# A change to a kernel

A Trainium2 kernel in Tile for eight cores. Each change is traced through the code before it is run; then its result is given, and at the end why.

## The reference

~~~python
import jax, jax.numpy as jnp
from jax import lax
import numpy as np
D_MODEL = 1024
BATCH = 1
SEQ = 512
DEPTH = 2
CHUNK = 64
EXPAND = 2
D_INNER = EXPAND * D_MODEL
POOL_WINDOWS = (2, 4, 8, 16)
N_POOL_GROUPS = len(POOL_WINDOWS)
POOL_GROUP = D_INNER // N_POOL_GROUPS
HGRN_HEAD_DIM = 128
HGRN_HEADS = D_INNER // HGRN_HEAD_DIM
N_MIXERS = 2
N_POOL_LAYERS = (DEPTH + 1) // 2
N_HGRN_LAYERS = DEPTH // 2
EPS = 1e-6
kernel_name = "hybrid_pool_hgrn2_stream_encoder"
def rms_norm(x, g):
    xf = x.astype(jnp.float32)
    y = xf * lax.rsqrt(jnp.mean(xf * xf, axis=-1, keepdims=True) + EPS)
    return (y * g.astype(jnp.float32)).astype(x.dtype)
def multiscale_pool(v):
    T = v.shape[1]
    vf = v.astype(jnp.float32)
    cs = jnp.cumsum(vf, axis=1)
    pos = jnp.arange(T, dtype=jnp.float32)
    outs = []
    for g, w in enumerate(POOL_WINDOWS):
        lo, hi = g * POOL_GROUP, (g + 1) * POOL_GROUP
        c = cs[..., lo:hi]
        prev = jnp.pad(c[:, :-w], ((0, 0), (w, 0), (0, 0)))
        cnt = jnp.minimum(pos + 1.0, float(w))[None, :, None]
        outs.append((c - prev) / cnt - vf[..., lo:hi])
    return jnp.stack(outs, axis=2).astype(v.dtype)
def pool_mixer(h, w_in, w_grp, scale, w_out):
    B, T, _ = h.shape
    u = h @ w_in
    v, gate = jnp.split(u, 2, axis=-1)
    p = multiscale_pool(v)
    m = jnp.einsum('btgc,gcd->btgd', p, w_grp).reshape(B, T, D_INNER) * scale
    return (m * jax.nn.silu(gate)) @ w_out
def hgrn2_chunk_scan(q, k, v, b):
    _, Bn, H, C, dk = q.shape
    dv = v.shape[-1]
    causal = jnp.tril(jnp.ones((C, C), dtype=bool))
    def step(S, xs):
        qc, kc, vc, bc = xs
        diff = bc[:, :, :, None, :] - bc[:, :, None, :, :]
        diff = jnp.where(causal[None, None, :, :, None], diff, -jnp.inf)
        A = jnp.einsum('bhtd,bhsd,bhtsd->bhts', qc, kc, jnp.exp(diff))
        o = (jnp.einsum('bhts,bhsv->bhtv', A, vc)
             + jnp.einsum('bhtd,bhdv->bhtv', qc * jnp.exp(bc), S))
        b_last = bc[:, :, -1:, :]
        S = (jnp.exp(b_last[:, :, 0, :])[..., None] * S
             + jnp.einsum('bhsd,bhsv->bhdv', kc * jnp.exp(b_last - bc), vc))
        return S, o
    S0 = jnp.zeros((Bn, H, dk, dv), jnp.float32)
    _, o = lax.scan(step, S0, (q, k, v, b))
    return o
def hgrn2_mixer(h, w_in, lb, norm_g, w_out):
    B, T, _ = h.shape
    N = T // CHUNK
    u = h @ w_in
    q, fz, i, gate = jnp.split(u, 4, axis=-1)
    fz = fz.astype(jnp.float32)
    lbf = lb.astype(jnp.float32)
    log_f = jnp.logaddexp(jnp.log(lbf), jnp.log1p(-lbf) + jax.nn.log_sigmoid(fz))
    k = (1.0 - lbf) * jax.nn.sigmoid(-fz)
    def to_chunks(a):
        return a.astype(jnp.float32).reshape(B, N, CHUNK, HGRN_HEADS, HGRN_HEAD_DIM).transpose(1, 0, 3, 2, 4)
    qc, kc, vc, lfc = to_chunks(q), to_chunks(k), to_chunks(i), to_chunks(log_f)
    bc = jnp.cumsum(lfc, axis=3)
    o = hgrn2_chunk_scan(qc, kc, vc, bc)
    o = o.transpose(1, 0, 3, 2, 4).reshape(B, T, HGRN_HEADS, HGRN_HEAD_DIM)
    o = o * lax.rsqrt(jnp.mean(o * o, axis=-1, keepdims=True) + EPS)
    o = (o * norm_g.astype(jnp.float32).reshape(HGRN_HEADS, HGRN_HEAD_DIM)).reshape(B, T, D_INNER)
    o = o.astype(h.dtype)
    return (o * jax.nn.silu(gate)) @ w_out
def setup_float32(seed: int = 0) -> dict:
    key = jax.random.key(0)
    ks = jax.random.split(key, 12)
    f32 = jnp.float32
    x = jax.random.normal(ks[0], (BATCH, SEQ, D_MODEL), f32)
    norm_g = 1.0 + 0.05 * jax.random.normal(ks[1], (DEPTH, D_MODEL), f32)
    pool_w_in = jax.random.normal(ks[2], (N_POOL_LAYERS, D_MODEL, 2 * D_INNER), f32) * D_MODEL ** -0.5
    pool_w_grp = jax.random.normal(ks[3], (N_POOL_LAYERS, N_POOL_GROUPS, POOL_GROUP, POOL_GROUP), f32) * POOL_GROUP ** -0.5
    pool_scale = 1.0 + 0.1 * jax.random.normal(ks[4], (N_POOL_LAYERS, D_INNER), f32)
    pool_w_out = jax.random.normal(ks[5], (N_POOL_LAYERS, D_INNER, D_MODEL), f32) * D_INNER ** -0.5
    hgrn_w_in = jax.random.normal(ks[6], (N_HGRN_LAYERS, D_MODEL, 4 * D_INNER), f32) * D_MODEL ** -0.5
    hgrn_lower_bounds = 0.5 * jax.random.normal(ks[7], (DEPTH, D_INNER), f32)
    hgrn_norm_g = 1.0 + 0.05 * jax.random.normal(ks[8], (N_HGRN_LAYERS, D_INNER), f32)
    hgrn_w_out = jax.random.normal(ks[9], (N_HGRN_LAYERS, D_INNER, D_MODEL), f32) * D_INNER ** -0.5
    final_g = 1.0 + 0.05 * jax.random.normal(ks[10], (D_MODEL,), f32)
    return {"x": x, "norm_g": norm_g, "pool_w_in": pool_w_in, "pool_w_grp": pool_w_grp,
            "pool_scale": pool_scale, "pool_w_out": pool_w_out, "hgrn_w_in": hgrn_w_in,
            "hgrn_lower_bounds": hgrn_lower_bounds, "hgrn_norm_g": hgrn_norm_g,
            "hgrn_w_out": hgrn_w_out, "final_g": final_g}
def reference_float32(x, norm_g, pool_w_in, pool_w_grp, pool_scale, pool_w_out, hgrn_w_in,
              hgrn_lower_bounds, hgrn_norm_g, hgrn_w_out, final_g):
    p = jax.nn.softmax(hgrn_lower_bounds.astype(jnp.float32), axis=0)
    lbs = jnp.cumsum(p, axis=0) - p[0:1]
    h = x
    for layer in range(DEPTH):
        hn = rms_norm(h, norm_g[layer])
        j = layer // N_MIXERS
        if layer % N_MIXERS == 0:
            y = pool_mixer(hn, pool_w_in[j], pool_w_grp[j], pool_scale[j], pool_w_out[j])
        else:
            y = hgrn2_mixer(hn, hgrn_w_in[j], lbs[layer], hgrn_norm_g[j], hgrn_w_out[j])
        h = h + y.astype(h.dtype)
    return rms_norm(h, final_g)
_drawn_inputs = setup_float32
def setup_float32(seed=0):
    import zlib
    import numpy as np
    out = dict(_drawn_inputs(seed))
    spreads = {}
    factors = {}
    for name, (base, spread) in spreads.items():
        noise = np.random.default_rng([zlib.crc32(name.encode()), seed]).standard_normal(out[name].shape)
        drawn = base * np.exp(spread * noise) if base else spread * noise
        out[name] = __import__('jax').numpy.asarray(drawn.astype(out[name].dtype))
    for name, factor in factors.items():
        out[name] = (out[name] * factor).astype(out[name].dtype)
    return out
def setup_inputs():
    return {k: jnp.asarray(v).astype(jnp.bfloat16) for k, v in setup_float32(0).items()}
def reference(**inputs):
    out = reference_float32(**{k: v.astype(jnp.float32) for k, v in inputs.items()})
    return jax.tree.map(lambda v: v.astype(jnp.bfloat16), out)
~~~

## The kernel

This version passes the check below.

~~~python
import numpy as np
import ml_dtypes
import concourse.bass as bass
from concourse import mybir
from concourse.libnrt import PhysicalAddress, get_dma_mask_from_physical, logical_to_physical_core_id
A = mybir.ActivationFunctionType
O = mybir.AluOpType
F = mybir.dt.float32
B = mybir.dt.bfloat16
U8 = mybir.dt.uint8
EPS = 1e-6
GROUPS = [list(range(8))]
LB_FLOOR = 2.0 ** -15
def input_shard_spec():
    quad = ("core_a", "core_b")
    octo = ("core_a", "core_b", "hbm")
    return {
        "pool_w_grp": (None, quad, None, None),
        "pool_w_out": (None, quad, None),
        "pool_scale": (None, quad),
        "hgrn_lower_bounds": (None, octo),
        "hgrn_norm_g": (None, octo),
    }
def _pool_tables():
    tab = np.zeros((8, 128, 416), np.float32)
    for core in range(8):
        g, th = core // 2, core % 2
        w = 2 << g
        for t in range(2):
            for i in range(128):
                pos = t * 256 + th * 128 + i
                cnt = float(min(pos + 1, w))
                tab[core, i, 128 + i] = 1.0
                tab[core, i, t * 256 + i] -= 1.0
                for back in range(min(pos + 1, w)):
                    s = i - back
                    if s >= 0:
                        tab[core, s, t * 256 + i] += 1.0 / cnt
                    else:
                        tab[core, t * 32 + 32 + s, 384 + t * 16 + i] += 1.0 / cnt
    return (tab * 32.0).astype(ml_dtypes.bfloat16)
def _statics():
    st = np.zeros((128, 480), np.float32)
    pi = np.arange(128)
    st[:, 0:128] = np.eye(128)
    st[:, 128:256] = pi[:, None] % 32 == pi[None, :] % 32
    st[:, 256:384] = pi[:, None] <= pi[None, :]
    for r in range(8):
        for j in range(16):
            st[r * 16 + j, 384 + (r % 2) * 16 + j] = 1.0
    for t in range(2):
        for th in range(2):
            for j in range(16):
                st[(2 * t + th) * 16 + j, 416 + t * 32 + th * 16 + j] = 1.0
    return st.astype(ml_dtypes.bfloat16)
def kernel(tc, ins, outs):
    nc = tc.nc
    tab_d = nc.inline_tensor(_pool_tables(), name="pool_tab")
    st_d = nc.inline_tensor(_statics(), name="static_tab")
    with tc.sbuf_pool(name="w", bufs=1) as wp, tc.sbuf_pool(name="s", bufs=1) as sb, \
            tc.psum_pool(name="ps", bufs=8) as pp:
        with tc.manual_schedule():
            _body(tc, nc, ins, outs[0], tab_d, st_d, wp, sb, pp)
def _body(tc, nc, ins, out, tab_d, st_d, wp, sb, pp):
    sp, act, dve, pool, pe = nc.sync, nc.scalar, nc.vector, nc.gpsimd, nc.tensor
    def ps(dt=F):
        return pp.tile([128, 512 if dt == F else 1024], dt, name="ps", tag="ps")
    xt = [wp.tile([128, 1024], B, name=f"xt{t}") for t in range(2)]
    xh = wp.tile([128, 1024], B, name="xh")
    tab = wp.tile([128, 416], B, name="tab")
    rows = wp.tile([8, 128], B, name="rows")
    rows2 = wp.tile([10, 128], B, name="rows2")
    w_v = wp.tile([128, 8, 512], B, name="w_v", tag="w_v")
    w_g = wp.tile([128, 8, 512], B, name="w_g", tag="w_g")
    w_m = wp.tile([128, 4, 512], B, name="w_m", tag="w_m")
    w_o = wp.tile([128, 4, 1024], B, name="w_o")
    st = wp.tile([128, 480], B, name="st")
    xo = wp.tile([128, 1024], B, name="xo")
    g1q = wp.tile([128, 256], B, name="g1q")
    gfq = wp.tile([128, 256], B, name="gfq")
    w_h = wp.tile([128, 8, 1024], B, name="w_h")
    w_2 = wp.tile([128, 16, 1024], B, name="w_2")
    zeros = sb.tile([128, 512], B, name="zeros")
    xsum = sb.tile([128, 128], F, name="xsum")
    mask = sb.tile([128, 128], U8, name="mask")
    dve.memset(zeros[:], 0.0)
    pool.memset(xh[64:128, :], 0.0)
    wm = ins["pool_w_grp"][0, 0].rearrange("(k p) c -> p k c", p=128)
    act.dma_start(out=xh[0:32, :], in_=ins["x"][0, 96:128, :])
    act.dma_start(out=w_m[:, 0:2, 0:256], in_=wm[:, 0:2, 0:256])
    pid = sp.partition_id()
    g_off = (pid // 2) * 512
    th_off = (pid % 2) * 128
    sp.dma_start(out=xt[0][:], in_=ins["x"][0, bass.ds(th_off, 128), :])
    sp.dma_start(out=tab[:], in_=tab_d[bass.ds(pid, 1), :, :].rearrange("o p f -> (o p) f"))
    sp.dma_start(out=xh[32:64, :], in_=ins["x"][0, bass.ds(th_off + 224, 32), :])
    sp.dma_start(out=xt[1][:], in_=ins["x"][0, bass.ds(th_off + 256, 128), :])
    act.dma_start(out=rows[:], in_=ins["norm_g"][0, :].rearrange("(k p) -> k p", p=128))
    wi = ins["pool_w_in"][0].rearrange("(k p) c -> p k c", p=128)
    for n in range(2):
        sp.dma_start(out=w_v[:, :, n * 256:n * 256 + 256], in_=wi[:, :, bass.ds(g_off + n * 256, 256)])
    for n in range(2):
        sp.dma_start(out=w_g[:, :, n * 256:n * 256 + 256], in_=wi[:, :, bass.ds(g_off + 2048 + n * 256, 256)])
    sp.dma_start(out=rows2[0:4, :], in_=ins["pool_scale"][0].rearrange("(k p) -> k p", p=128))
    sp.dma_start(out=rows2[4:8, :], in_=ins["hgrn_lower_bounds"].rearrange("l (h p) -> (l h) p", p=128))
    sp.dma_start(out=rows2[8:10, :], in_=ins["hgrn_norm_g"][0].rearrange("(h p) -> h p", p=128))
    sp.dma_start(out=w_m[:, 2:4, 0:256], in_=wm[:, 2:4, 0:256])
    sp.dma_start(out=w_m[:, :, 256:512], in_=wm[:, :, 256:512])
    wo = ins["pool_w_out"][0].rearrange("(k p) c -> p k c", p=128)
    for n in range(2):
        sp.dma_start(out=w_o[:, :, n * 512:n * 512 + 512], in_=wo[:, :, n * 512:n * 512 + 512])
    sp.dma_start(out=st[:], in_=st_d[:])
    sp.dma_start(out=xo[0:64, :], in_=ins["x"][0].rearrange("(T f) c -> T f c", T=4)[:, bass.ds(pid * 16, 16), :])
    for dst, src in ((g1q, ins["norm_g"][1]), (gfq, ins["final_g"])):
        sp.dma_start(out=dst[:], in_=src.rearrange("(q c) -> q c", q=4).unsqueeze(1).to_broadcast([4, 32, 256]))
    wh = ins["hgrn_w_in"][0].rearrange("(k p) c -> p k c", p=128)
    def load_wh(part):
        sp.dma_start(out=w_h[:, :, part * 256:part * 256 + 256],
                     in_=wh[:, :, bass.ds(pid * 256 + part * 2048, 256)])
    load_wh(1)
    act.preload_act_table_set("silu_and_others")
    nhalf = sb.tile([128, 8], F, name="nhalf")
    pool.memset(nhalf[:], -0.5)
    def warm(n):
        if n:
            p = ps()
            for _ in range(n):
                pe.matmul(p[:], zeros[:, 0:128], zeros[:], start=True, stop=True)
    mk = lambda nm, shape, dt: [sb.tile(shape, dt, name=f"{nm}_{u}") for u in range(2)]
    bcum = mk("bcum", [128, 2, 257], F)
    yp = mk("yp", [128, 1024], B)
    yr = [sb.tile([128, 512], B, name=f"yr{i}") for i in range(2)] + [sb.tile([128, 1024], B, name="yr2")]
    hT = mk("hT", [128, 2, 16, 8], B)
    HT = mk("HT", [128, 2, 8, 16, 8], B)
    zs = [mk(f"zs{t}", [128, 8, 32], B) for t in range(2)]
    zr = [mk(f"zr{t}", [128, 8, 32], B) for t in range(2)]
    osb = mk("osb", [128, 256], B)
    oall = mk("oall", [128, 2, 1024], B)
    dve.memset(oall[0][:], 0.0)
    pool.memset(oall[1][:], 0.0)
    pool.memset(xo[64:128, :], 0.0)
    shared = [x[:] for x in (*yr, *HT, *zr[0], *zr[1], *oall)]
    with tc.collective(replica_groups=GROUPS, shared_outs=shared, sems=11) as cc:
        sems = list(cc.sems)
        def exchange(dst, dst_ap, src_ap, **pat):
            s = sems.pop(0)
            inc = cc.remote_dma_broadcast_einops(dst_ap, src_ap, remote_sem=s, **pat)
            cc.wait_inc(s, inc, acquire=[dst[:]])
        ss = sb.tile([128, 3], F, name="ss")
        sp2 = sb.tile([128, 4], F, name="sp2")
        sph = sb.tile([64, 2], F, name="sph")
        junk = sb.tile([128, 1024], B, name="junk")
        junk2 = sb.tile([128, 1024], B, name="junk2")
        r0 = sb.tile([128, 3], F, name="r0")
        cst = sb.tile([128, 18], F, name="cst")
        rr = sb.tile([128, 544], B, name="rr")
        XT = [sb.tile([128, 8, 2, 128], B, name=f"XT_{u}", tag=f"big{u}") for u in range(2)]
        c0, c1 = slice(0, 512), slice(512, 1024)
        def sq_dve(dst, x, n):
            dve.scalar_tensor_tensor(junk2[0:n, 0:x.shape[-1]], x, 1.0, x, O.mult, O.mult, accum_out=dst)
        def sq_act(dst, x, n):
            act.activation(junk[0:n, 0:x.shape[-1]], x, A.Square, accum_out=dst)
        def r_pow(i, lo, hi):
            pool.tensor_tensor(r0[lo:hi, i:i + 1], ss[lo:hi, i:i + 1], nhalf[lo:hi, 0:1], O.pow)
        sq_dve(sph[0:32, 0:1], xh[0:32, c0], 32)
        sq_act(sph[0:32, 1:2], xh[0:32, c1], 32)
        dve.scalar_tensor_tensor(ss[0:32, 0:1], sph[0:32, 0:1], 1024 * EPS, sph[0:32, 1:2], O.add, O.add)
        r_pow(0, 0, 32)
        sq_dve(sp2[:, 0:1], xt[0][:, c0], 128)
        sq_act(sp2[:, 1:2], xt[0][:, c1], 128)
        dve.scalar_tensor_tensor(ss[:, 1:2], sp2[:, 0:1], 1024 * EPS, sp2[:, 1:2], O.add, O.add)
        r_pow(1, 0, 128)
        warm(11)
        pc = ps()
        pe.matmul(pc[:, 0:8], rows[:], tab[0:8, 128:136], start=True, stop=True)
        warm(2)
        dve.memset(rr[:, 512:544], 0.0)
        dve.tensor_scalar(rr[0:32, 512:528], tab[0:32, 384:400], r0[0:32, 0:1], None, O.mult)
        dve.tensor_scalar(rr[:, 0:256], tab[:, 0:256], r0[:, 1:2], None, O.mult)
        dve.tensor_scalar(cst[:, 0:8], pc[:, 0:8], 1.0 / 32, None, O.mult)
        act.activation(junk[32:64, :], xh[32:64, :], A.Square, accum_out=sph[32:64, 0:1])
        sq_dve(sp2[:, 2:3], xt[1][:, c0], 128)
        sq_act(sp2[:, 3:4], xt[1][:, c1], 128)
        dve.scalar_tensor_tensor(ss[:, 2:3], sp2[:, 2:3], 1024 * EPS, sp2[:, 3:4], O.add, O.add)
        r_pow(2, 0, 128)
        dve.tensor_scalar(ss[32:64, 0:1], sph[32:64, 0:1], 1024 * EPS, None, O.add)
        r_pow(0, 32, 64)
        def rr1():
            dve.tensor_scalar(rr[:, 256:512], tab[:, 128:384], r0[:, 2:3], None, O.mult)
            dve.tensor_scalar(rr[32:64, 528:544], tab[32:64, 400:416], r0[32:64, 0:1], None, O.mult)
        for u in range(2):
            pool.memset(bcum[u][:, :, 0:1], 0.0)
        ones = sb.tile([128, 128], B, name="ones")
        pool.memset(ones[:], 1.0)
        epsc = sb.tile([128, 1], F, name="epsc")
        pool.memset(epsc[:], EPS)
        px = {}
        def transp(t):
            for k in range(8):
                p = ps()
                pe.matmul(p[:, 0:256], xt[t][:, k * 128:k * 128 + 128],
                          rr[:, t * 256:t * 256 + 256], start=True, stop=True)
                pe.matmul(p[:, t * 128:t * 128 + 16], xh[:, k * 128:k * 128 + 128],
                          rr[:, 512 + t * 16:528 + t * 16], start=False, stop=True, skip_group_check=True)
                px[t, k] = p
                if t == 0:
                    xt_evac(t, k, 0, 128)
                else:
                    xt_evac(t, k, 0, 256)
        def xt_evac(t, k, lo, hi):
            dst = XT[t][:, k].rearrange("p b c -> p (b c)")[:, lo:hi]
            if k % 2 == 0:
                dve.tensor_scalar(dst, px[t, k][:, lo:hi], cst[:, k:k + 1], None, O.mult)
            else:
                act.activation(dst, px[t, k][:, lo:hi], A.Copy, scale=cst[:, k:k + 1])
        pT = mk("pT", [128, 4, 128], B)
        sg = mk("sg", [128, 4, 128], B)
        z0 = mk("z0", [128, 4, 128], B)
        pv, pg = {}, {}
        def proj0(bank, w, t, x, mts):
            if t not in bank:
                bank[t] = ps()
            for mt in mts:
                for k in range(8):
                    pe.matmul(bank[t][:, mt * 128:mt * 128 + 128], w[:, k, mt * 128:mt * 128 + 128], XT[t][:, k, x, :],
                              start=(k == 0), stop=(k == 7))
        def v0_evac(t):
            dve.tensor_copy(pT[t][:].rearrange("p a b -> p (a b)"), pv[t][:])
        def g0_evac(t):
            act.activation(sg[t][:].rearrange("p a b -> p (a b)"), pg[t][:], A.Silu)
        def grp(t, mts=(0, 1, 2, 3), pm=None):
            pm = pm or ps()
            for mt in mts:
                for k in range(4):
                    pe.matmul(pm[:, mt * 128:mt * 128 + 128], w_m[:, k, mt * 128:mt * 128 + 128],
                              pT[t][:, k, :], start=(k == 0), stop=(k == 3))
            return pm
        def z0_mul(t, pm, mts=(0, 1, 2, 3)):
            for mt in mts:
                dve.scalar_tensor_tensor(z0[t][:, mt, :], pm[:, mt * 128:mt * 128 + 128], cst[:, 8 + mt:9 + mt],
                                         sg[t][:, mt, :], O.mult, O.mult)
        py0 = {}
        def y0(t, n, ks=(0, 1, 2, 3)):
            if ks[0] == 0:
                py0[t, n] = ps()
            for k in ks:
                pe.matmul(py0[t, n][:], z0[t][:, k, :], w_o[:, k, n * 512:n * 512 + 512],
                          start=(k == 0), stop=(k == 3))
        def y0_evac(t, n, eng):
            dst = yp[t][:, n * 512:n * 512 + 512]
            if eng is dve:
                dve.tensor_copy(dst, py0[t, n][:])
            else:
                act.activation(dst, py0[t, n][:], A.Copy)
        def y0_send(t, n=0):
            dst = yr[t * 2 + n]
            w = dst.shape[-1]
            exchange(dst, dst[:], yp[t][:, n * w:n * w + w], rearrange="R (S p) f -> S (R p) f")
        def yr_cols(t, q):
            return yr[q // 2][:, q % 2 * 256:q % 2 * 256 + 256] if t == 0 else yr[2][:, q * 256:q * 256 + 256]
        hn = sb.tile([128, 2, 256], B, name="hn")
        ss1 = sb.tile([128, 2], F, name="ss1")
        ms1 = sb.tile([128, 2], F, name="ms1")
        r1 = sb.tile([128, 2], F, name="r1")
        jk = sb.tile([128, 256], B, name="jk")
        ph, pn, pt = {}, {}, {}
        ident = st[:, 0:128]
        def n_x(t):
            ph[t] = ps()
            for q in range(4):
                pe.matmul(ph[t][q * 32:q * 32 + 32, 0:256], st[:, 416 + t * 32:448 + t * 32],
                          xo[:, q * 256:q * 256 + 256], start=True, stop=False, tile_position=(0, q * 32))
        def n_sum(t):
            for q in range(4):
                pe.matmul(ph[t][q * 32:q * 32 + 32, 0:256], st[:, 384:416], yr_cols(t, q),
                          start=False, stop=True, tile_position=(0, q * 32))
        def n_sq(t):
            act.activation(jk[:], ph[t][:, 0:256], A.Square, accum_out=ss1[:, t:t + 1])
        def n_r(t):
            pn[t] = ps()
            pe.matmul(pn[t][:, 0:1], xsum[:], ss1[:, t:t + 1], start=True, stop=True)
            dve.tensor_scalar(ms1[:, t:t + 1], pn[t][:, 0:1], 1.0 / 1024, EPS, O.mult, O.add)
            pool.tensor_tensor(r1[:, t:t + 1], ms1[:, t:t + 1], nhalf[:, 0:1], O.pow)
        def rsq(dst, src):
            act.activation(dst, src, A.Ln, scale=1.0 / 1024, bias=epsc[:])
            act.activation(dst, dst, A.Exp, scale=-0.5)
        def n_rx(t):
            pn[t] = ps()
            pe.matmul(pn[t][:, 0:1], xsum[:], ss1[:, t:t + 1], start=True, stop=True)
            rsq(r1[:, t:t + 1], pn[t][:, 0:1])
        def n_hn(t):
            dve.scalar_tensor_tensor(hn[:, t, :], ph[t][:, 0:256], r1[:, t:t + 1], g1q[:], O.mult, O.mult)
        def n_tr(t):
            for c in range(2):
                p = pt[t, c] = ps(B)
                pe.transpose(p[:, 0:128], hn[:, t, c * 128:c * 128 + 128], ident)
        def n_send(t):
            dst = hT[t][:].rearrange("p a j (q c) -> p c q (a j)", c=2)
            for c in range(2):
                srcp = pt[t, c][:, 0:128].rearrange("p (q f) -> p q f", q=4)
                if t == 1:
                    dve.tensor_copy(dst[:, c], srcp)
                else:
                    act.activation(dst[:, c], srcp, A.Copy)
            exchange(HT[t], HT[t][:].rearrange("p a r j k -> p a r (j k)"),
                     hT[t][:].rearrange("p a j k -> p a (j k)"), repeat="R p a f -> S p a R f")
        ldiff = sb.tile([128, 2], F, name="ldiff")
        ltan = sb.tile([128, 2], F, name="ltan")
        lbv = sb.tile([128, 2], F, name="lbv")
        om = sb.tile([128, 2], F, name="om")
        lnom = sb.tile([128, 2], F, name="lnom")
        nlnom = sb.tile([128, 2], F, name="nlnom")
        ngf = sb.tile([128, 2], F, name="ngf")
        transp(0)
        rr1()
        for k in range(8):
            xt_evac(0, k, 128, 256)
        proj0(pv, w_v, 0, 0, (0, 1))
        transp(1)
        proj0(pv, w_v, 0, 0, (2, 3))
        v0_evac(0)
        proj0(pg, w_g, 0, 1, (0, 1))
        pc2 = ps()
        pe.matmul(pc2[:, 0:10], rows2[:], tab[0:10, 128:138], start=True, stop=True)
        dve.tensor_scalar(cst[:, 8:18], pc2[:, 0:10], 1.0 / 32, None, O.mult)
        pool.tensor_tensor(ldiff[:], cst[:, 14:16], cst[:, 12:14], O.subtract)
        act.activation(ltan[:], ldiff[:], A.Tanh, scale=0.5)
        pool.tensor_scalar(lbv[:], ltan[:], 0.5, 0.5, O.mult, O.add)
        pool.tensor_scalar(lbv[:], lbv[:], LB_FLOOR, None, O.max)
        pool.tensor_scalar(om[:], ltan[:], -0.5, 0.5, O.mult, O.add)
        pool.tensor_scalar(om[:], om[:], LB_FLOOR, None, O.max)
        proj0(pg, w_g, 0, 1, (2, 3))
        g0_evac(0)
        pm0 = grp(0, (0, 1))
        z0_mul(0, pm0, (0, 1))
        pm0 = grp(0, (2, 3))
        z0_mul(0, pm0, (2, 3))
        proj0(pv, w_v, 1, 1, (0,))
        y0(0, 0)
        y0_evac(0, 0, dve)
        y0_send(0, 0)
        proj0(pv, w_v, 1, 1, (1,))
        y0(0, 1)
        y0_evac(0, 1, act)
        y0_send(0, 1)
        proj0(pv, w_v, 1, 1, (2, 3))
        v0_evac(1)
        n_x(0)
        n_x(1)
        dve.tensor_copy(w_h[:, 0, 0:1], yp[0][:, 1023:1024])
        load_wh(0)
        dve.tensor_copy(xsum[:], st[:, 128:256])
        pool.tensor_copy(mask[:], st[:, 256:384])
        proj0(pg, w_g, 1, 0, (0,))
        n_sum(0)
        n_sq(0)
        proj0(pg, w_g, 1, 0, (1,))
        n_r(0)
        n_hn(0)
        proj0(pg, w_g, 1, 0, (2, 3))
        g0_evac(1)
        pm1 = grp(1, (0, 1))
        n_tr(0)
        n_send(0)
        pm2 = grp(1, (2, 3))
        act.preload_act_table_set("natural_log_exp_and_others")
        act.activation(lnom[:], om[:], A.Ln)
        z0_mul(1, pm1, (0, 1))
        dve.tensor_copy(w_h[:, 0, 512:513], hT[0][:, 1, 15, 7:8])
        load_wh(2)
        z0_mul(1, pm2, (2, 3))
        y0(1, 0, (0, 1))
        y0(1, 0, (2, 3))
        y0_evac(1, 0, dve)
        y0(1, 1)
        y0_evac(1, 1, act)
        y0_send(1)
        dve.tensor_copy(w_h[:, 0, 768:769], yp[1][:, 1023:1024])
        load_wh(3)
        dve.tensor_scalar(nlnom[:], lnom[:], -1.0, None, O.mult)
        w2 = ins["hgrn_w_out"][0].rearrange("(k p) c -> p k c", p=128)
        def load_w2(gate, ks):
            dve.tensor_copy(w_2[:, ks[0]:ks[-1] + 2:2, 0:1].rearrange("p a b -> p (a b)"), gate)
            for k in ks:
                sp.dma_start(out=w_2[:, k:k + 2, :], in_=w2[:, k:k + 2, :])
        Hm = [HT[t][:].rearrange("p a r j k -> p k a (r j)") for t in range(2)]
        ra = wp.tile([128, 8, 512], B, name="ra", tag="w_v")
        rb = wp.tile([128, 8, 512], B, name="rb", tag="w_g")
        rc = wp.tile([128, 4, 512], B, name="rc", tag="w_m")
        q1, k1, qi, ki = ([ra[:, 2 * i], ra[:, 2 * i + 1]] for i in range(4))
        eq, AL, sgm, gcl = ([rb[:, 2 * i], rb[:, 2 * i + 1]] for i in range(4))
        vv, ALl = ([rc[:, 2 * i], rc[:, 2 * i + 1]] for i in range(2))
        fcl = mk("fcl", [128, 512], F)
        eL = [sb.tile([128, 2, 512], F, name=f"eL_{u}", tag=f"big{u}") for u in range(2)]
        ee = [x[:, 0] for x in eL]
        Ls = [x[:, 1] for x in eL]
        Ms = mk("Ms", [128, 512], F)
        fd = mk("fd", [128, 164], F)
        fc = mk("fc", [128, 164], F)
        QL = {hs: mk(f"QL{hs}", [128, 256 // hs, hs], B) for hs in (64, 32, 16)}
        KL = {hs: mk(f"KL{hs}", [128, 256 // hs, hs], B) for hs in (64, 32, 16)}
        kT = mk("kT", [128, 512], B)
        U0 = sb.tile([128, 2, 128], B, name="U0")
        S2 = sb.tile([128, 2, 128], B, name="S2")
        S3 = sb.tile([128, 2, 128], B, name="S3")
        sqo = mk("sqo", [128, 512], B)
        zo, rz = eq, AL
        pq, pv1, pg1, po_, pss, pal, pu_, pk_ = ({} for _ in range(8))
        hc = lambda h: slice(h * 256, h * 256 + 256)
        ac = lambda a: slice(a * 128, a * 128 + 128)
        def proj_f(t, h, ks=range(8), p=None):
            p = p or ps()
            for k in ks:
                pe.matmul(p[:, 0:256], w_h[:, k, 256 + h * 128:384 + h * 128], Hm[t][:, k],
                          start=(k == 0), stop=(k == 7))
            return p
        def clamp(t, h, p):
            dve.tensor_scalar(fcl[t][:, hc(h)], p[:, 0:256], -60.0, lnom[:, h:h + 1], O.max, O.subtract)
        def elm_e(t, h):
            act.activation(ee[t][:, hc(h)], fcl[t][:, hc(h)], A.Exp, scale=-1.0, bias=nlnom[:, h:h + 1])
        def elm(t, h):
            elm_e(t, h)
            elm_l(t, h)
        def elm_l(t, h, which=(0, 1)):
            if 0 in which:
                act.activation(Ls[t][:, hc(h)], ee[t][:, hc(h)], A.Ln, bias=1.0)
            if 1 in which:
                act.activation(Ms[t][:, hc(h)], ee[t][:, hc(h)], A.Ln, scale=lbv[:, h:h + 1], bias=1.0)
        def wsum(t, h):
            pool.tensor_tensor(fcl[t][:, hc(h)], fcl[t][:, hc(h)], Ls[t][:, hc(h)], O.add)
        def proj_q(t, h, ks=range(8)):
            if h == 0 and ks[0] == 0:
                pq[t] = ps()
            for k in ks:
                pe.matmul(pq[t][:, hc(h)], w_h[:, k, h * 128:128 + h * 128], Hm[t][:, k],
                          start=(k == 0), stop=(k == 7))
        def proj_g(t, h, ks=range(8)):
            if ks[0] == 0:
                pg1[t, h] = ps()
            c = hc(0)
            for k in ks:
                pe.matmul(pg1[t, h][:, c], w_h[:, k, 768 + h * 128:896 + h * 128], Hm[t][:, k],
                          start=(k == 0), stop=(k == 7))
        def proj_v(t, th, ks=range(8)):
            if ks[0] == 0 and (th == 0 or t == 1):
                pv1.setdefault(t, []).append(ps())
            c = hc(th if t == 0 else 0)
            for k in ks:
                pe.matmul(pv1[t][-1][:, c], Hm[t][:, k, th], w_h[:, k, 512:768], start=(k == 0), stop=(k == 7))
        def v_evac(t, th=None):
            c = slice(0, 512) if th is None else hc(th)
            src = pv1[t][th or 0][:, 0:c.stop - c.start]
            act.activation(vv[t][:, c], src, A.Copy)
        def hcs(hs):
            return slice(hs[0] * 256, hs[-1] * 256 + 256)
        def g_clamp(t, hs=(0, 1)):
            for h in hs:
                dve.tensor_scalar(gcl[t][:, hc(h)], pg1[t, h][:, hc(0)], -60.0, None, O.max)
        def g_exp(t, hs=(0, 1)):
            act.activation(ee[t][:, hcs(hs)], gcl[t][:, hcs(hs)], A.Exp, scale=-1.0)
        def g_sig(t, step, hs=(0, 1)):
            if step == 0:
                act.activation(ee[t][:, hcs(hs)], ee[t][:, hcs(hs)], A.Ln, bias=1.0)
            else:
                act.activation(sgm[t][:, hcs(hs)], ee[t][:, hcs(hs)], A.Exp, scale=-1.0)
        def g_div(t, hs=(0, 1)):
            pool.tensor_tensor(sgm[t][:, hcs(hs)], gcl[t][:, hcs(hs)], sgm[t][:, hcs(hs)], O.mult)
        bc = [x[:, :, 1:257] for x in bcum]
        def cum(t, h):
            dve.tensor_tensor_scan(bc[t][:, h], Ms[t][:, hc(h)], Ls[t][:, hc(h)], 0.0, O.add, O.subtract)
        def refsub(t, h):
            v = bc[t][:, h].rearrange("p (n e) -> p n e", e=16)
            dve.tensor_tensor(Ms[t][:, hc(h)].rearrange("p (n e) -> p n e", e=16), v,
                              v[:, :, 7].unsqueeze(2).to_broadcast([128, 16, 16]), O.subtract)
        def wadd(t, h):
            dve.tensor_tensor(fcl[t][:, hc(h)], fcl[t][:, hc(h)], Ms[t][:, hc(h)], O.add)
        def factors(t, eng, kinds):
            R = bc[t].rearrange("p h (n e) -> p h n e", e=16)[:, :, :, 7]
            bst = bcum[t][:, :, 0:256].rearrange("p h (t e) -> p h t e", e=128)[:, :, :, 0]
            ben = bc[t].rearrange("p h (t e) -> p h t e", e=128)[:, :, :, 127]
            for kind in kinds:
                if kind == 5:
                    eng.tensor_tensor(fd[t][:, 160:164].rearrange("p (h t) -> p h t", h=2), ben, bst, O.subtract)
                    continue
                if kind < 2:
                    ref, g = (bst, ben)[kind], 2
                else:
                    hs = 256 >> kind
                    ref, g = bc[t].rearrange("p h (i e) -> p h i e", e=2 * hs)[:, :, :, hs - 1], 128 // hs
                eng.tensor_tensor(fd[t][:, kind * 32:kind * 32 + 32].rearrange("p (h i n) -> p h i n", h=2, i=g),
                                  R.rearrange("p h (i n) -> p h i n", i=g),
                                  ref.unsqueeze(3).to_broadcast([128, 2, g, 16 // g]), O.subtract)
        def exps(t, h):
            exps_q(t, h)
            exps_k(t, h)
        def exps_q(t, h):
            act.activation(eq[t][:, hc(h)], Ms[t][:, hc(h)], A.Exp)
        def exps_k(t, h):
            act.activation(k1[t][:, hc(h)], fcl[t][:, hc(h)], A.Exp, scale=-1.0)
        def fexps(t):
            act.activation(fd[t][:], fd[t][:], A.Abs)
            act.activation(fc[t][:], fd[t][:], A.Exp, scale=-1.0)
        def dec(t, a):
            return fc[t][:, 160 + a:161 + a]
        def bcf(t, kind, i, lo, hi):
            f = fc[t][:, kind * 32:kind * 32 + 32].rearrange("p (i n) -> p i n", i=i)[:, :, lo:hi]
            return f.unsqueeze(3).to_broadcast([128, i, hi - lo, 16])
        def tok(x, i, lo, hi):
            return x.rearrange("p (i n e) -> p i n e", i=i, e=16)[:, :, lo:hi, :]
        def half(x, th):
            return x.rearrange("p (h t n e) -> p h t n e", h=2, t=2, e=16)[:, :, th]
        def fhalf(t, kind, th):
            f = fc[t][:, kind * 32:kind * 32 + 32].rearrange("p (h t n) -> p h t n", h=2, t=2)[:, :, th]
            return f.unsqueeze(3).to_broadcast([128, 2, 8, 16])
        def mul_q1(t):
            dve.tensor_tensor(q1[t], pq[t][:], eq[t], O.mult)
        def mul_ki(t, eng):
            if t == 0:
                eng.tensor_tensor(tok(ki[t], 1, 0, 32), tok(k1[t], 1, 0, 32), bcf(t, 1, 1, 0, 32), O.mult)
            else:
                eng.tensor_tensor(half(ki[t], 0), half(k1[t], 0), fhalf(t, 1, 0), O.mult)
        def mul_qi(t, eng):
            if t == 1:
                eng.tensor_tensor(tok(qi[t], 1, 0, 32), tok(q1[t], 1, 0, 32), bcf(t, 0, 1, 0, 32), O.mult)
            else:
                eng.tensor_tensor(half(qi[t], 1), half(q1[t], 1), fhalf(t, 0, 1), O.mult)
        def mul_ql(t, hss, eng=pool):
            for hs in hss:
                n, i = hs // 16, 256 // hs
                eng.tensor_tensor(QL[hs][t][:].rearrange("p i (n e) -> p i n e", e=16), tok(q1[t], i, n, 2 * n),
                                   bcf(t, {64: 2, 32: 3, 16: 4}[hs], i, n, 2 * n), O.mult)
        def mul_kl(t, hss, eng=dve):
            for hs in hss:
                n, i = hs // 16, 256 // hs
                eng.tensor_tensor(KL[hs][t][:].rearrange("p i (n e) -> p i n e", e=16), tok(k1[t], i, 0, n),
                                  bcf(t, {64: 2, 32: 3, 16: 4}[hs], i, 0, n), O.mult)
        def kt(t):
            pk = ps(B)
            aa = (0, 1, 2, 3) if t == 0 else (0, 2)
            for i, a in enumerate(aa):
                pe.transpose(pk[:, ac(i)], ki[t][:, ac(a)], ident)
            pk_[t] = pk
        def kt_evac(t):
            n = (512, 256)[t]
            act.activation(kT[t][:, 0:n], pk_[t][:, 0:n], A.Copy)
        def leaf(t):
            pl = ps()
            for a in range(4):
                pe.matmul(pl[:, ac(a)], k1[t][:, ac(a)], q1[t][:, ac(a)], start=True, stop=True)
            pal[t] = pl
        def al_evac(t):
            pl = pal[t]
            dve.copy_predicated(ALl[t].rearrange("p (a b) -> p a b", a=4),
                                mask[:].unsqueeze(1).to_broadcast([128, 4, 128]),
                                pl[:].rearrange("p (a b) -> p a b", a=4))
        def offd(t):
            po = pal[t]
            for hs in (64, 32, 16):
                for i in range(256 // hs):
                    s0 = (i * 2 * hs) % 128
                    c0 = i * 2 * hs + hs
                    pe.matmul(po[s0:s0 + hs, c0:c0 + hs], KL[hs][t][:, i, :], QL[hs][t][:, i, :],
                              start=True, stop=True, skip_group_check=True)
        def vt(t, h, th):
            return vv[t][:, th * 256 + h * 128:th * 256 + h * 128 + 128]
        def state0():
            pu_[0] = ps()
            for a in range(4):
                pe.matmul(pu_[0][:, ac(a)], kT[0][:, ac(a)], vt(0, a // 2, a % 2), start=True, stop=True)
        def state0_evac():
            act.activation(U0[:], pu_[0][:].rearrange("p (h t c) -> p h t c", h=2, t=2)[:, :, 0], A.Copy)
        def state0_s2():
            for h in range(2):
                dve.scalar_tensor_tensor(S2[:, h, :], U0[:, h, :], dec(0, 2 * h + 1), pu_[0][:, ac(2 * h + 1)],
                                         O.mult, O.add)
        def state1():
            pu = ps()
            for h in range(2):
                pe.matmul(pu[:, ac(h)], kT[1][:, ac(h)], vt(1, h, 0), start=True, stop=True)
            return pu
        def state1_s3(pu):
            for h in range(2):
                dve.scalar_tensor_tensor(S3[:, h, :], S2[:, h, :], dec(1, 2 * h), pu[:, ac(h)], O.mult, O.add)
        def o_mm(t, aa=(0, 2, 1, 3)):
            if aa[0] == 0:
                po_[t] = ps()
            p = po_[t]
            for a in aa:
                h, th = a // 2, a % 2
                T = 2 * t + th
                pe.matmul(p[:, ac(a)], vt(t, h, th), ALl[t][:, ac(a)], start=True, stop=(T == 0))
                if T > 0:
                    state = (None, U0, S2, S3)[T][:, h, :]
                    pe.matmul(p[:, ac(a)], state, qi[t][:, ac(a)], start=False, stop=True)
        def o_sq(t, hs=(0, 1)):
            c = slice(hs[0] * 256, hs[-1] * 256 + 256)
            act.activation(sqo[t][:, c], po_[t][:, c], A.Square)
        def o_g(t, hs=(0, 1), g=None):
            g = g or sgm
            for h in hs:
                dve.scalar_tensor_tensor(zo[t][:, hc(h)], po_[t][:, hc(h)], cst[:, 16 + h:17 + h], g[t][:, hc(h)],
                                         O.mult, O.mult)
        def o_gate(t, hs):
            dve.tensor_tensor(zo[t][:, hcs(hs)], zo[t][:, hcs(hs)], rz[t][:, hcs(hs)], O.mult)
        def o_ss(t, hs=(0, 1)):
            c = slice(hs[0] * 256, hs[-1] * 256 + 256)
            pss[t] = ps()
            pe.matmul(pss[t][:, c], ones[:], sqo[t][:, c], start=True, stop=True)
        def o_r(t, step, hs=(0, 1)):
            c = slice(hs[0] * 256, hs[-1] * 256 + 256)
            if step == 0:
                act.activation(Ms[t][:, c], pss[t][:, c], A.Ln, scale=1.0 / 128, bias=epsc[:])
            else:
                act.activation(rz[t][:, c], Ms[t][:, c], A.Exp, scale=-0.5)
        rs = sb.tile([128, 4], F, name="rs")
        dg = sb.tile([128, 256], B, name="dg")
        prz = {}
        def o_ss1(h):
            pss[1 + h] = ps()
            if h == 0:
                pe.matmul(pss[1][:, 0:256], ones[:], sqo[1][:, hc(0)], start=True, stop=True)
            else:
                for a in range(2):
                    pe.matmul(pss[2][:, a:a + 1], sqo[1][:, ac(2 + a)], ones[:, 0:1], start=True, stop=True)
        def o_r1(step):
            if step == 0:
                act.activation(rs[:, 0:2], pss[2][:, 0:2], A.Ln, scale=1.0 / 128, bias=epsc[:])
            else:
                act.activation(rs[:, 2:4], rs[:, 0:2], A.Exp, scale=-0.5)
        def o_diag():
            for a in range(2):
                dve.tensor_scalar(dg[:, ac(a)], ident, rs[:, 2 + a:3 + a], None, O.mult)
        def o_spread():
            prz[1] = ps()
            pe.matmul(prz[1][:, 0:256], ones[:], dg[:], start=True, stop=True)
        def o_gate1():
            dve.tensor_tensor(zo[1][:, hc(1)], zo[1][:, hc(1)], prz[1][:, 0:256], O.mult)
        def o_send(t, h):
            v = lambda x: x[:, hc(h)].rearrange("p (a s j) -> p a s j", a=2, s=8)
            dst = zs[t][h][:].rearrange("p s (a j) -> p a s j", a=2)
            dve.tensor_tensor(dst, v(zo[t]), v((rz, sgm)[t][t]), O.mult)
            exchange(zr[t][h], zr[t][h][:], zs[t][h][:], rearrange="R p S f -> S p R f")
        ss3 = sb.tile([128, 2], F, name="ss3")
        r3 = sb.tile([128, 2], F, name="r3")
        yg = mk("yg", [128, 256], B)
        ssb = sb.tile([128, 2], B, name="ssb")
        py = ph
        def yproj(t, h, rs=range(8)):
            for r in rs:
                for q in range(4):
                    pe.matmul(py[t][q * 32:q * 32 + 32, 0:256], zr[t][h][:, r, :],
                              w_2[:, r * 2 + h, q * 256:q * 256 + 256],
                              start=False, stop=True, tile_position=(0, q * 32), skip_group_check=True)
        def final_a(t):
            act.activation(jk[:], py[t][:, 0:256], A.Square, accum_out=ss3[:, t:t + 1])
            if t == 0:
                dve.tensor_copy(ssb[:, 0:1], ss3[:, 0:1])
                dve.tensor_tensor(ssb[:, 1:2], ss3[:, 0:1], ssb[:, 0:1], O.subtract)
        def final_b(t):
            p2 = ps()
            if t == 0:
                for i in range(2):
                    pe.matmul(p2[:, 0:1], st[:, 128:256], ssb[:, i:i + 1], start=(i == 0), stop=(i == 1))
            else:
                pe.matmul(p2[:, 0:1], xsum[:], ss3[:, t:t + 1], start=True, stop=True)
            dve.tensor_tensor(yg[t][:], py[t][:, 0:256], gfq[:], O.mult)
            rsq(r3[:, t:t + 1], p2[:, 0:1])
            dve.tensor_scalar(osb[t][:], yg[t][:], r3[:, t:t + 1], None, O.mult)
        def gather():
            for arm in tc.SwitchCoreId([mybir.EngineType.Pool], n=128):
                rank = arm.logical % 8
                phys = [logical_to_physical_core_id(arm.logical - rank + r, arm.node_id_4) for r in range(8)]
                to = PhysicalAddress.from_phys(phys[0])
                masks = [get_dma_mask_from_physical(p, phys[0]) for p in phys]
                eng = [e for e in range(16) if masks[rank] >> e & 1]
                for t in range(2):
                    moves = []
                    for i in range(8):
                        q, th = i // 2, i % 2
                        dst = oall[t][rank * 16:rank * 16 + 16, th, q * 256:q * 256 + 256]
                        moves.append(bass.RemoteDMATransfer(
                            dma_engine_mask=sum(1 << e for e in eng[i::8]), srcs=[osb[t][i * 16:i * 16 + 16, :]],
                            dsts=[bass.Dst(dst, rid=to.rid, pnc=to.pnc, write_sem=sems[t].sem)]))
                    cc.remote_dma_fused(moves)
                    if rank == 0:
                        cc.wait_inc(sems[t], sum(m.bit_count() for m in masks), acquire=[oall[t][:]])
        def store(t):
            for th in range(2):
                r0w = t * 256 + th * 128
                (sp if th == 0 else act).dma_start(out=out[0, r0w:r0w + 128, :], in_=oall[t][:, th, :])
        pool.memset(ALl[0], 0.0)
        pool.memset(ALl[1], 0.0)
        p0 = [None, None]
        p1 = [None, None]
        p0[0] = proj_f(0, 0)
        clamp(0, 0, p0[0])
        p0[1] = proj_f(0, 1)
        elm_e(0, 0)
        n_sum(1)
        load_w2(yr[2][:, 0:1], (0,))
        elm_l(0, 0, (0,))
        n_sq(1)
        elm_l(0, 0, (1,))
        clamp(0, 1, p0[1])
        wsum(0, 0)
        proj_q(0, 0, (0, 1, 2, 3, 4))
        n_rx(1)
        elm_e(0, 1)
        proj_q(0, 0, (5, 6, 7))
        cum(0, 0)
        n_hn(1)
        elm_l(0, 1)
        refsub(0, 0)
        wsum(0, 1)
        proj_q(0, 1)
        n_tr(1)
        n_send(1)
        load_w2(hT[1][:, 0, 0, 0:7], (2, 4, 6, 8, 10, 12, 14))
        wadd(0, 0)
        exps(0, 0)
        proj_v(0, 0)
        proj_v(0, 1)
        cum(0, 1)
        factors(0, pool, (1, 2, 3, 4, 0, 5))
        refsub(0, 1)
        wadd(0, 1)
        exps(0, 1)
        fexps(0)
        proj_g(0, 0)
        mul_q1(0)
        mul_ql(0, (64, 32, 16))
        mul_ki(0, dve)
        mul_kl(0, (64,))
        mul_qi(0, pool)
        v_evac(0)
        p1[0] = proj_f(1, 0)
        clamp(1, 0, p1[0])
        mul_kl(0, (32,))
        p1[1] = proj_f(1, 1)
        elm(1, 0)
        clamp(1, 1, p1[1])
        mul_kl(0, (16,))
        elm(1, 1)
        kt(0)
        leaf(0)
        kt_evac(0)
        wsum(1, 0)
        g_clamp(0, (0,))
        cum(1, 0)
        proj_g(0, 1)
        offd(0)
        g_clamp(0, (1,))
        refsub(1, 0)
        wsum(1, 1)
        cum(1, 1)
        exps_q(1, 0)
        g_exp(0, (0,))
        proj_q(1, 0)
        wadd(1, 0)
        refsub(1, 1)
        factors(1, pool, (2, 3, 4, 1))
        factors(1, dve, (0, 5))
        exps_k(1, 0)
        state0()
        exps_q(1, 1)
        wadd(1, 1)
        al_evac(0)
        proj_q(1, 1)
        act.activation(fd[1][:], fd[1][:], A.Abs)
        exps_k(1, 1)
        act.activation(fc[1][:], fd[1][:], A.Exp, scale=-1.0)
        state0_evac()
        g_exp(0, (1,))
        g_sig(0, 0)
        mul_q1(1)
        proj_v(1, 0)
        proj_v(1, 1, (0, 1, 2, 3))
        o_mm(0)
        mul_ki(1, pool)
        mul_kl(1, (64, 32, 16))
        mul_ql(1, (64, 32))
        mul_ql(1, (16,), dve)
        mul_qi(1, pool)
        v_evac(1, 0)
        kt(1)
        leaf(1)
        kt_evac(1)
        o_sq(0)
        g_sig(0, 1)
        proj_v(1, 1, (4, 5, 6, 7))
        v_evac(1, 1)
        pu1 = state1()
        state0_s2()
        offd(1)
        state1_s3(pu1)
        al_evac(1)
        o_ss(0)
        o_r(0, 0)
        g_div(0, (0,))
        g_div(0, (1,))
        o_r(0, 1)
        o_g(0, (0,))
        o_g(0, (1,))
        proj_g(1, 0, (0, 1, 2, 3, 4))
        o_mm(1, (0, 2, 1, 3))
        o_sq(1, (0,))
        o_sq(1, (1,))
        proj_g(1, 0, (5, 6, 7))
        o_send(0, 0)
        g_clamp(1, (0,))
        o_send(0, 1)
        proj_g(1, 1, (0, 1))
        o_ss1(0)
        proj_g(1, 1, (2, 3))
        o_ss1(1)
        proj_g(1, 1, (4, 5, 6, 7))
        o_r(1, 0, (0,))
        g_exp(1, (0,))
        o_r1(0)
        o_r(1, 1, (0,))
        g_sig(1, 0, (0,))
        o_r1(1)
        g_sig(1, 1, (0,))
        o_g(1, (0,), gcl)
        g_clamp(1, (1,))
        g_exp(1, (1,))
        g_sig(1, 0, (1,))
        o_gate(1, (0,))
        o_diag()
        o_send(1, 0)
        o_g(1, (1,), gcl)
        g_sig(1, 1, (1,))
        yproj(0, 0)
        yproj(0, 1, (0, 1, 2, 3))
        o_spread()
        yproj(0, 1, (4, 5, 6, 7))
        o_gate1()
        o_send(1, 1)
        final_a(0)
        yproj(1, 0)
        final_b(0)
        yproj(1, 1)
        final_a(1)
        final_b(1)
        gather()
        dve.tensor_copy(oall[0][:, :, 0:1], oall[0][:, :, 0:1])
        store(0)
        store(1)
~~~

## The check

Each version is built for the chip and then run in the instruction-level simulator with its race detector on. The run must end, and the outputs must be finite and agree with the reference within bounds. A version can fail by a data race, a semaphore race, a deadlock, NaN or inf, wrong values, a read of memory that it has not written, or a refusal by the build. The simulator fills memory that was never written with NaN and refuses most reads of bytes that still belong to an earlier tile. Tile gives a tile its slot at its first write; tiles of one tag take their slots in the order in which the code first writes them, while other ready work may be reordered; a deadlock over slots is found when the kernel is built.

## Change 1, to the kernel above

~~~diff
--- before.py
+++ after.py
@@ -156,10 +156,10 @@
         rr = sb.tile([128, 544], B, name="rr")
         XT = [sb.tile([128, 8, 2, 128], B, name=f"XT_{u}", tag=f"big{u}") for u in range(2)]
         c0, c1 = slice(0, 512), slice(512, 1024)
-        def sq_dve(dst, x, n):
-            dve.scalar_tensor_tensor(junk2[0:n, 0:x.shape[-1]], x, 1.0, x, O.mult, O.mult, accum_out=dst)
-        def sq_act(dst, x, n):
-            act.activation(junk[0:n, 0:x.shape[-1]], x, A.Square, accum_out=dst)
+        def sq_dve(dst, x, n, lo=0):
+            dve.scalar_tensor_tensor(junk2[lo:lo + n, 0:x.shape[-1]], x, 1.0, x, O.mult, O.mult, accum_out=dst)
+        def sq_act(dst, x, n, lo=0):
+            act.activation(junk[lo:lo + n, 0:x.shape[-1]], x, A.Square, accum_out=dst)
         def r_pow(i, lo, hi):
             pool.tensor_tensor(r0[lo:hi, i:i + 1], ss[lo:hi, i:i + 1], nhalf[lo:hi, 0:1], O.pow)
         sq_dve(sph[0:32, 0:1], xh[0:32, c0], 32)
@@ -170,6 +170,10 @@
         sq_act(sp2[:, 1:2], xt[0][:, c1], 128)
         dve.scalar_tensor_tensor(ss[:, 1:2], sp2[:, 0:1], 1024 * EPS, sp2[:, 1:2], O.add, O.add)
         r_pow(1, 0, 128)
+        sq_dve(sph[32:64, 0:1], xh[32:64, c0], 32, 32)
+        sq_act(sph[32:64, 1:2], xh[32:64, c1], 32, 32)
+        dve.scalar_tensor_tensor(ss[32:64, 0:1], sph[32:64, 0:1], 1024 * EPS, sph[32:64, 1:2], O.add, O.add)
+        r_pow(0, 32, 64)
         warm(11)
         pc = ps()
         pe.matmul(pc[:, 0:8], rows[:], tab[0:8, 128:136], start=True, stop=True)
@@ -178,13 +182,10 @@
         dve.tensor_scalar(rr[0:32, 512:528], tab[0:32, 384:400], r0[0:32, 0:1], None, O.mult)
         dve.tensor_scalar(rr[:, 0:256], tab[:, 0:256], r0[:, 1:2], None, O.mult)
         dve.tensor_scalar(cst[:, 0:8], pc[:, 0:8], 1.0 / 32, None, O.mult)
-        act.activation(junk[32:64, :], xh[32:64, :], A.Square, accum_out=sph[32:64, 0:1])
         sq_dve(sp2[:, 2:3], xt[1][:, c0], 128)
         sq_act(sp2[:, 3:4], xt[1][:, c1], 128)
         dve.scalar_tensor_tensor(ss[:, 2:3], sp2[:, 2:3], 1024 * EPS, sp2[:, 3:4], O.add, O.add)
         r_pow(2, 0, 128)
-        dve.tensor_scalar(ss[32:64, 0:1], sph[32:64, 0:1], 1024 * EPS, None, O.add)
-        r_pow(0, 32, 64)
         def rr1():
             dve.tensor_scalar(rr[:, 256:512], tab[:, 128:384], r0[:, 2:3], None, O.mult)
             dve.tensor_scalar(rr[32:64, 528:544], tab[32:64, 400:416], r0[32:64, 0:1], None, O.mult)
@@ -196,34 +197,35 @@
         pool.memset(epsc[:], EPS)
         px = {}
         def transp(t):
-            for k in range(8):
+            for kp in range(4):
                 p = ps()
-                pe.matmul(p[:, 0:256], xt[t][:, k * 128:k * 128 + 128],
-                          rr[:, t * 256:t * 256 + 256], start=True, stop=True)
-                pe.matmul(p[:, t * 128:t * 128 + 16], xh[:, k * 128:k * 128 + 128],
-                          rr[:, 512 + t * 16:528 + t * 16], start=False, stop=True, skip_group_check=True)
-                px[t, k] = p
-                if t == 0:
-                    xt_evac(t, k, 0, 128)
-                else:
-                    xt_evac(t, k, 0, 256)
+                for i in range(2):
+                    k = 2 * kp + i
+                    pe.matmul(p[:, i * 256:i * 256 + 256], xt[t][:, k * 128:k * 128 + 128],
+                              rr[:, t * 256:t * 256 + 256], start=True, stop=True)
+                    c = i * 256 + t * 128
+                    pe.matmul(p[:, c:c + 16], xh[:, k * 128:k * 128 + 128],
+                              rr[:, 512 + t * 16:528 + t * 16], start=False, stop=True, skip_group_check=True)
+                    px[t, k] = p
+                for i in range(2):
+                    xt_evac(t, 2 * kp + i, 0, 128 if t == 0 else 256)
         def xt_evac(t, k, lo, hi):
             dst = XT[t][:, k].rearrange("p b c -> p (b c)")[:, lo:hi]
-            if k % 2 == 0:
-                dve.tensor_scalar(dst, px[t, k][:, lo:hi], cst[:, k:k + 1], None, O.mult)
+            o = k % 2 * 256
+            if k // 2 % 2 == 1:
+                dve.tensor_scalar(dst, px[t, k][:, o + lo:o + hi], cst[:, k:k + 1], None, O.mult)
             else:
-                act.activation(dst, px[t, k][:, lo:hi], A.Copy, scale=cst[:, k:k + 1])
+                act.activation(dst, px[t, k][:, o + lo:o + hi], A.Copy, scale=cst[:, k:k + 1])
         pT = mk("pT", [128, 4, 128], B)
         sg = mk("sg", [128, 4, 128], B)
         z0 = mk("z0", [128, 4, 128], B)
         pv, pg = {}, {}
-        def proj0(bank, w, t, x, mts):
+        def proj0(bank, w, t, x, mts, by_k=False):
             if t not in bank:
                 bank[t] = ps()
-            for mt in mts:
-                for k in range(8):
-                    pe.matmul(bank[t][:, mt * 128:mt * 128 + 128], w[:, k, mt * 128:mt * 128 + 128], XT[t][:, k, x, :],
-                              start=(k == 0), stop=(k == 7))
+            for mt, k in ([(mt, k) for k in range(8) for mt in mts] if by_k else [(mt, k) for mt in mts for k in range(8)]):
+                pe.matmul(bank[t][:, mt * 128:mt * 128 + 128], w[:, k, mt * 128:mt * 128 + 128], XT[t][:, k, x, :],
+                          start=(k == 0), stop=(k == 7), skip_group_check=by_k)
         def v0_evac(t):
             dve.tensor_copy(pT[t][:].rearrange("p a b -> p (a b)"), pv[t][:])
         def g0_evac(t):
@@ -312,10 +314,10 @@
         nlnom = sb.tile([128, 2], F, name="nlnom")
         ngf = sb.tile([128, 2], F, name="ngf")
         transp(0)
+        proj0(pv, w_v, 0, 0, (0, 1), True)
         rr1()
         for k in range(8):
             xt_evac(0, k, 128, 256)
-        proj0(pv, w_v, 0, 0, (0, 1))
         transp(1)
         proj0(pv, w_v, 0, 0, (2, 3))
         v0_evac(0)
~~~

### Trace

1. Hunks in the diff's order.
 - `sq_dve`/`sq_act` gain `lo`, which moves the scratch rows in `junk2`/`junk`.
 - The statistic of `xh[32:64]` is issued earlier and split over DVE and ACT into `sph[32:64, 0:2]`, then `ss[32:64, 0:1]` and `r0[32:64, 0:1]`.
 - The old forms of that statistic (one full-width Square, one `tensor_scalar`, one `r_pow`) are removed.
 - `transp` puts two k per `ps` tile (tag "ps", 8 slots): four tiles per t, columns 0:256 and 256:512.
 - `xt_evac` reads at offset `o` and chooses its engine by `k // 2 % 2`.
 - `proj0` gains `by_k`, with k as the outer loop and `skip_group_check=by_k`.
 - `proj0(pv, w_v, 0, 0, (0, 1), True)` moves to just after `transp(0)`, ahead of `rr1()` and the second-half evacuations.

2. The halo statistic. `sq_dve(sph[32:64, 0:1], xh[32:64, c0], 32, 32)` reads and writes rows 32..63 only, with `junk2[32:64, 0:512]` as output. Both tensor inputs are the same access pattern, so both SBUF inputs start in quadrant 1 and the different-quadrant hazard does not arise. `sq_act` fills `sph[32:64, 1:2]` from columns 512:1024. The sum is then (first half + 1024·EPS + second half), the same quantity as before up to rounding. `sph` is [64, 2], so column 1 of rows 32..63 exists and is written before it is read. The DMA `xh[32:64, :]` is issued earlier in the code. `r0[32:64, 0:1]` is written by `r_pow(0, 32, 64)` before `rr1` reads it. The removed writes have no remaining reader. This closes.

3. `transp(0)`, kp = 0. The tile is 512 fp32 columns, which is 2048 bytes, one bank. For i = 0: a matmul to columns 0:256 with `start=True`, then the halo matmul to 0:16 with `start=False`. Does the halo add? The first matmul set the bits of columns 0:256, so it does. For i = 1: `start=True` on columns 256:512 clears the bits of the whole bank but no data. Does any later matmul add to columns 0:256? No, both matmuls of i = 0 are already issued, and TensorE matmuls complete in program order. The halo of i = 1 goes to c = 256, set by its own first matmul. The middle trip kp = 2 (k = 4, 5) and the last, kp = 3 (k = 6, 7), run alike. For t = 1, c = 128 and 384, the pool halves of `tab[:, 128:384]`. The values hold.

4. Do DVE and ACT read one bank together? Pair kp holds k = 2kp and 2kp+1. `k // 2 % 2` equals `kp % 2`, so kp = 0 and 2 go wholly to ACT and 1 and 3 wholly to DVE. The deferred `xt_evac(0, k, 128, 256)` uses the same choice. Each bank has one reading engine, and its evacuations are written after all four matmuls of the tile. `o` = 0 or 256 matches `i * 256`. This closes.

5. Could slots deadlock? The warm tile, `pc` and the second warm tile take three first writes, `transp(0)` four more, and `pv[0]` the eighth. `transp(1)` needs four: the first three follow completed warm/`pc` uses (`cst` is read out earlier), and the fourth needs kp = 0 of t = 0, whose last reads are the second-half evacuations, written before `transp(1)` and depending only on existing tiles. `proj0` waits for `XT[0]` block 0, written by the first evacuations. There is no cycle.

6. Are inputs ready for the moved projection? It reads `XT[0][:, k, 0, :]`, that is columns 0:128 of each k, which `xt_evac(t, k, 0, 128)` writes inside `transp(0)`. `rr1` only writes `rr[:, 256:512]` and `rr[32:64, 528:544]`, and `transp(0)` reads 0:256 and 512:528. Nothing is missing.

7. `by_k`, mts = (0, 1). The list is (0,0), (1,0), (0,1), (1,1), ..., (0,7), (1,7) as (mt, k), all into the single tile `bank[t]`. By columns:
 - (mt 0, k 0): `start=True` writes columns 0:128 and sets their bits.
 - (mt 1, k 0): `start=True` writes columns 128:256. Which bits does it clear? The output covers partitions 0..127 of the same bank. The Trainium skill, on PSUM, gives the zero region as the whole 2 KiB bank times the quadrants written, whichever bytes are written. So the bits of columns 0:128 are cleared while their data stays.
 - (mt 0, k 1): `start=False` on columns 0:128 finds the bits clear, overwrites with the k = 1 product and sets the bits. The k = 0 product is lost.
 - (mt 1, k 1): bits of 128:256 are set, so it adds.
 - The middle trip k = 4 and the last, k = 7, add for both, since no further `start=True` occurs.
 Result: columns 128:256 hold the sum over k = 0..7, but columns 0:128 hold only k = 1..7. The same PSUM text states that two groups open at once in one bank and quadrant cannot both use the first flag, and that no error is raised.

8. Would something stop it? `skip_group_check=True` is passed on these matmuls, which by its name turns off the group check. The lost data had been written, and the later read by `v0_evac` finds written, finite values. No race arises, since all are TensorE matmuls in order. The remaining `proj0(pv, w_v, 0, 0, (2, 3))` uses mt-outer order: its `start=True` clears bits when columns 0:256 are already finished, so it is harmless.

9. Size of the error. `pT[0][:, 0, :]` misses the contribution of model channels 0..127, one eighth of the 1024-long contraction, in 128 of each group's 512 channels, on every core, for positions 0..255. That is about 1/8 of the energy of a quarter of the channels, or about 1/32 of the group mix, hence about 18% relative error in `m` and in `y` for those tokens. With `y` near 0.5 beside `x` near 1, `h` is off by roughly 8%, well above bf16 rounding, and the HGRN state of the second layer carries part of it to later tokens. No later normalization restores a missing term.

10. Weighing. The statistics, paired banks, engine split and slots close. The interleaved groups fail deterministically on every schedule, silently and with finite numbers. The forecast is wrong values, with the remaining doubt only in how loose the bounds are.

Verdict before the run: it gives wrong values (chance of passing: 4 in 100).

### Result

The version gave wrong values.

~~~text
AssertionError: relative error 7.869601e-02 > 2e-2
assert 0.07869601319876617 < 0.02
~~~

## Trying a fix

Step 7 found it: the relative error 7.869601e-02 against the bound 2e-2 is the k = 0 product lost from columns 0:128 of `pv[0]`. The repair leaves one `start=True` in the interleaved call, on its first matmul, which clears the bits for both groups.

~~~diff
--- before.py
+++ after.py
@@ -226,5 +226,5 @@
             for mt, k in ([(mt, k) for k in range(8) for mt in mts] if by_k else [(mt, k) for mt in mts for k in range(8)]):
                 pe.matmul(bank[t][:, mt * 128:mt * 128 + 128], w[:, k, mt * 128:mt * 128 + 128], XT[t][:, k, x, :],
-                          start=(k == 0), stop=(k == 7), skip_group_check=by_k)
+                          start=(k == 0 and (not by_k or mt == mts[0])), stop=(k == 7), skip_group_check=by_k)
         def v0_evac(t):
             dve.tensor_copy(pT[t][:].rearrange("p a b -> p (a b)"), pv[t][:])
~~~

The matmul (mt 0, k 0) clears the whole bank, so (mt 1, k 0) finds clear bits in columns 128:256 and overwrites; k = 1 to 7 then add in both column ranges. The call keeps its place and order, and calls without `by_k` keep their flags. The pairs in `transp` finish before the next start. The new risk is small: a first write without start into fresh columns, where stale bits cannot survive the first clear. Chance of passing: 93 in 100.

The patched version passed the check.

The pass confirms that the second `start=True` in the open bank was the fault: that flag is all the patch changes. It cures the fault, adds no order, and gives up nothing of the change; `skip_group_check=by_k` stays on for the call. By the same rule, separate `ps()` tiles for the two groups of the call would also do, at the price of a slot and at least a second read in `v0_evac`. The patched version was not run on a chip.

## Why change 1 failed

The rule comes from the Trainium skill's PSUM page: a matmul with the first flag clears the written bits, not the data, over the whole 2 KiB bank in every quadrant it writes, and one without it overwrites where the bit is clear. Before the change mt was outermost, so each group ended before the next `start=True`. A chip would be harmed too: the skill reports the same overwrite as measured on trn2, with no error raised.

The trace in hindsight. The forecast was right, by the real cause. Step 7 decided it, listing the matmuls in order and applying the whole-bank clear. Of the 16 matmuls two carried `start=True`; the patched version leaves one.

Step 9's final size rested on guessed magnitudes of `x` and `y`; its "roughly 8%" is for `h`, whereas the message measures the output. Step 8 read `skip_group_check` by its name; what the group check says of this loop without it is not run.

The patched version keeps the earlier halo statistic, the paired `transp` tiles and the moved projection, and it allocates as many slots as step 5 counted. Its pass agrees with what steps 2 to 6 closed.

To carry over. When a change interleaves accumulation groups, for instance by making k the outer loop, check whether two groups open at once share a PSUM bank and quadrant, because a `start=True` issued while another group there is unfinished clears that group's written bits even where the columns are disjoint.
